# Row sums of ReLU(x) over the last axis, float32

A Trainium2 kernel in Tile, and a series of changes to it. Each change is traced through the code, then its result is given.

The kernel treats `x` as 16384 rows of 1024 values and gives each partition 128 row sums, held in `res` except for the last 128 rows, which lie one per partition. SP loads 16 rows per partition at a time into three rotating buffers, and the closing rows in smaller loads, each load on its own semaphore, and a load that starts the reuse of a buffer waits for the `sems.dve` count in `freed`. ScalarE clamps rows for VectorE to reduce, or either engine clamps and sums one row in one instruction through `accum_out`. The closing rows are cut between ScalarE, VectorE and GpSimd, and their partial sums meet through `halves`, `last` and `column`, ordered by `sems.act`, `sems.dve`, `sems.pool` and `sems.fin`. SP stores the sums when those counts are reached, then clears the semaphores and waits for `sems.stored`.

## The reference

~~~python
import numpy as np
def setup_inputs():
    batch, seq, dim = 32, 512, 1024
    return {
        "x": np.random.randn(batch, seq, dim).astype(np.float32),
    }
def reference(x: np.ndarray) -> np.ndarray:
    relu_x = np.maximum(x, 0)
    return np.sum(relu_x, axis=-1).astype(np.float32)
import numpy as _np_drawn
_drawn = setup_inputs
def setup_inputs():
    _np_drawn.random.seed(223192317)
    return _drawn()
~~~

## The kernel

This version passes the check below.

~~~python
import concourse.bass as bass
import concourse.tile as tile
from concourse import mybir
F32 = mybir.dt.float32
RELU = mybir.ActivationFunctionType.Relu
MAX, ADD = mybir.AluOpType.max, mybir.AluOpType.add
P = 128
ROWS = 16
NBUF = 3
TWO = [[16], [16], [8, 8], [8, 8], [8, 8], [7, 7], []]
ACT = [0, 0, 0, 0, 0, 2, 8]
DVE = [0, 0, 0, 0, 0, 0, 8]
TAIL = [8, 4]
HEAD = 254
HEAD_ACT = 516
FIRST, FIRST_ACT = 573, 240
LAST_ACT = 180
BLOCK = 32
EARLY = 1
def kernel_body(tc: tile.TileContext, x: bass.AP, out: bass.AP):
    nc = tc.nc
    sems = Semaphores(tc)
    tc.close()
    tc.compile()
    nc.cur_bb = nc.bb_map[tc.start_bb_name]
    body = nc.cur_bb.bb.instructions
    ends = list(body)
    body.clear()
    n_stores = relu_sum(nc, sems, x, out)
    body.extend(ends)
    nc.cur_bb = nc.bb_map[tc.start_bb_name + "_end"]
    nc.cur_bb.bb.instructions.clear()
    nums = sorted(s.num for s in (*sems.loads, sems.act, sems.dve, sems.pool, sems.fin))
    cleared = range(nums[0], nums[-1] + 1)
    assert len(cleared) == len(nums)
    nc.sync.sem_clear(cleared)
    nc.sync.wait_ge(sems.stored, 16 * n_stores).then_inc(sems.stored, -16 * n_stores)
    open_without_barrier(tc, EARLY)
class Semaphores:
    def __init__(self, tc: tile.TileContext):
        n = len(TWO) + len(TAIL) + 4
        self.loads = [tc.alloc_semaphore(f"load{i}") for i in range(n)]
        self.act = tc.alloc_semaphore("act")
        self.dve = tc.alloc_semaphore("dve")
        self.pool = tc.alloc_semaphore("pool")
        self.fin = tc.alloc_semaphore("fin")
        self.end = self.loads[-1]
        self.stored = tc.alloc_semaphore("stored")
def relu_sum(nc, sems: Semaphores, x: bass.AP, out: bass.AP):
    x_flat = x.flatten_outer_dims()
    N, D = x_flat.shape
    NT = N // P
    NB = len(TWO)
    assert N == P * NT == P * ROWS * (NB + 1)
    assert sum(TAIL) == ROWS - 4
    assert HEAD + HEAD + HEAD_ACT == D
    bufs = [nc.alloc_sbuf_tensor(f"io{i}", [P, ROWS, D], F32) for i in range(NBUF)]
    res = nc.alloc_sbuf_tensor("res", [P, NT], F32)
    n_last = D - FIRST
    split = nc.alloc_sbuf_tensor("split", [P, FIRST], F32)
    last = nc.alloc_sbuf_tensor("last", [P, 2 + n_last], F32)
    halves = nc.alloc_sbuf_tensor("halves", [P, 4], F32)
    column = nc.alloc_sbuf_tensor("column", [P, BLOCK], F32)
    across = nc.alloc_sbuf_tensor("across", [P, BLOCK], F32)
    N1 = P * ROWS
    xf = x_flat[:N1].rearrange("(p m) d -> p m d", p=P)
    N2 = N - P
    xv = x_flat[N1:N2].rearrange("(p m) d -> p m d", p=P)
    xl = x_flat[N2:]
    o_flat = out.rearrange("b s -> (b s)")
    of = o_flat[:N1].rearrange("(p m) -> p m", p=P)
    ov = o_flat[N1:N2].rearrange("(p m) -> p m", p=P)
    ol = o_flat[N2:].rearrange("(b i) -> b i", i=BLOCK)
    def rows(m, n):
        if m < ROWS:
            return xf[:, m : m + n, :]
        return xv[:, m - ROWS : m - ROWS + n, :]
    def sums(m, n):
        if m < ROWS:
            return of[:, m : m + n], res[:, m : m + n]
        return ov[:, m - ROWS : m - ROWS + n], res[:, m : m + n]
    n_load = n_act = n_dve = n_store = 0
    def load(dst, src, after=None):
        nonlocal n_load
        dma = nc.sync.dma_start(out=dst, in_=src)
        if after:
            dma.wait_op(sems.dve, after[1], "sem-ge")
        dma.then_inc(sems.loads[n_load], 16)
        n_load += 1
        return sems.loads[n_load - 1]
    def store(m, n, act, sem, count):
        nonlocal n_store
        dst, src = sums(m, n)
        if act:
            nc.sync.wait_ge(sems.act, act)
        nc.sync.dma_start(out=dst, in_=src).wait_op(sem, count, "sem-ge").then_inc(
            sems.stored, 16
        )
        n_store += 1
    def clamp(ap, loaded):
        nonlocal n_act
        if n_act == 0:
            nc.scalar.preload_act_table(RELU).wait_op(loaded, 16, "sem-ge")
            loaded = None
        i = nc.scalar.activation(out=ap, in_=ap, func=RELU)
        if loaded is not None:
            i.wait_op(loaded, 16, "sem-ge")
        i.then_inc(sems.act, 1)
        n_act += 1
    def total(ap, m, n):
        nonlocal n_dve
        nc.vector.tensor_reduce(
            out=res[:, m : m + n], in_=ap, axis=mybir.AxisListType.X, op=ADD
        ).wait_op(sems.act, n_act, "sem-ge").then_inc(sems.dve, 1)
        n_dve += 1
    def act_row(ap, accum_out, loaded):
        nonlocal n_act
        i = nc.scalar.activation(out=ap, in_=ap, func=RELU, accum_out=accum_out)
        if loaded is not None:
            i.wait_op(loaded, 16, "sem-ge")
        i.then_inc(sems.act, 1)
        n_act += 1
    def dve_row(ap, accum_out, loaded):
        nonlocal n_dve
        i = nc.vector.tensor_scalar(
            out=ap,
            in0=ap,
            scalar1=0.0,
            scalar2=None,
            op0=MAX,
            op1=ADD,
            accum_out=accum_out,
        )
        if loaded is not None:
            i.wait_op(loaded, 16, "sem-ge")
        i.then_inc(sems.dve, 1)
        n_dve += 1
    nc.gpsimd.memset(column[:, :], 0.0).then_inc(sems.pool, 1)
    freed = []
    m = 0
    for j in range(NB):
        buf = bufs[j % NBUF]
        loaded = load(buf[:, :, :], rows(m, ROWS), j >= NBUF and freed[j - NBUF])
        c = 0
        act_waits = dve_waits = loaded
        for n in TWO[j]:
            clamp(buf[:, c : c + n, :], act_waits)
            total(buf[:, c : c + n, :], m + c, n)
            act_waits = None
            c += n
        for _ in range(ACT[j]):
            act_row(buf[:, c, :], res[:, m + c : m + c + 1], act_waits)
            act_waits = None
            c += 1
        for _ in range(DVE[j]):
            dve_row(buf[:, c, :], res[:, m + c : m + c + 1], dve_waits)
            dve_waits = None
            c += 1
        assert c == ROWS
        freed.append((n_act, n_dve))
        m += ROWS
    buf = bufs[NB % NBUF]
    c = 0
    for n in TAIL:
        loaded = load(
            buf[:, c : c + n, :], rows(m, n), None if c else freed[NB - NBUF]
        )
        for i in range(n):
            if i % 2 == 0 or (n == 8 and i == 7):
                act_row(buf[:, c, :], res[:, m : m + 1], loaded if i == 0 else None)
            else:
                dve_row(buf[:, c, :], res[:, m : m + 1], loaded if i == 1 else None)
            c += 1
            m += 1
    flat = buf[:, :, :].rearrange("p c d -> p (c d)")
    src = rows(m, 3).rearrange("p c d -> p (c d)")
    at = c * D
    head = 2 * D + HEAD
    end = 3 * D
    loaded = load(flat[:, at : at + head], src[:, :head])
    act_row(buf[:, c, :], res[:, m : m + 1], loaded)
    dve_row(buf[:, c + 1, :], res[:, m + 1 : m + 2], loaded)
    clamped = flat[:, at + 2 * D : at + head]
    nc.gpsimd.tensor_scalar(
        out=clamped, in0=clamped, scalar1=0.0, scalar2=None, op0=MAX
    ).wait_op(loaded, 16, "sem-ge").then_inc(sems.pool, 1)
    loaded = load(flat[:, at + head : at + end], src[:, head:end])
    act_row(flat[:, at + head + HEAD : at + end], halves[:, 1:2], loaded)
    raw = flat[:, at + head : at + head + HEAD]
    nc.vector.wait_ge(sems.pool, 2)
    nc.vector.scalar_tensor_tensor(
        out=clamped,
        in0=raw,
        scalar=0.0,
        in1=clamped,
        op0=MAX,
        op1=ADD,
        accum_out=halves[:, 0:1],
    ).wait_op(loaded, 16, "sem-ge").then_inc(sems.dve, 1)
    n_dve += 1
    nc.gpsimd.wait_ge(sems.act, n_act)
    nc.gpsimd.tensor_tensor(
        out=res[:, m + 2 : m + 3], in0=halves[:, 0:1], in1=halves[:, 1:2], op=ADD
    ).wait_op(sems.dve, n_dve, "sem-ge").then_inc(sems.pool, 1)
    loaded = load(split[:, :], xl[:, :FIRST])
    act_row(split[:, :FIRST_ACT], last[:, 0:1], loaded)
    dve_row(split[:, FIRST_ACT:], last[:, 1:2], loaded)
    loaded = load(last[:, 2:], xl[:, FIRST:])
    assert loaded is sems.end
    store(0, ROWS, freed[0][0], sems.dve, freed[0][1])
    store(ROWS, NT - ROWS - 1, 0, sems.pool, 3)
    cut = 2 + n_last - LAST_ACT
    nc.scalar.activation(
        out=last[:, cut:], in_=last[:, cut:], func=RELU, accum_out=halves[:, 2:3]
    ).wait_op(loaded, 16, "sem-ge").then_inc(sems.fin, 1)
    nc.vector.wait_ge(sems.act, n_act)
    nc.vector.wait_ge(sems.dve, n_dve)
    nc.vector.tensor_scalar(
        out=last[:, :cut],
        in0=last[:, :cut],
        scalar1=0.0,
        scalar2=None,
        op0=MAX,
        op1=ADD,
        accum_out=halves[:, 3:4],
    ).wait_op(loaded, 16, "sem-ge").then_inc(sems.fin, 1)
    nc.vector.tensor_tensor(
        out=column[:, 0:1], in0=halves[:, 2:3], in1=halves[:, 3:4], op=ADD
    ).wait_op(sems.fin, 2, "sem-ge").then_inc(sems.fin, 1)
    nc.vector.transpose(out=across[:, :], in_=column[:, :]).wait_op(
        sems.fin, 3, "sem-ge"
    ).then_inc(sems.fin, 1)
    nc.sync.dma_start(out=ol, in_=across[::BLOCK, :]).wait_op(
        sems.fin, 4, "sem-ge"
    ).then_inc(sems.stored, 16)
    n_store += 1
    return n_store
def open_without_barrier(tc: tile.TileContext, n_loads: int):
    SP = mybir.EngineType.SP
    blocks = tc.nc.main_func.blocks
    opening = blocks[0].instructions
    body = next(b for b in blocks if b.name == tc.start_bb_name).instructions
    for i in list(opening):
        if isinstance(i, (mybir.InstDrain, mybir.InstEventSemaphore)):
            opening.remove(i)
    loads = [i for i in body if i.engine == SP][:n_loads]
    for i in loads:
        assert isinstance(i, mybir.InstDMACopy)
        body.remove(i)
    at = next(n for n, i in enumerate(opening) if i.engine == SP)
    opening[at:at] = loads
_INS = ['x']
_OUTS = [((32, 512), 'float32')]
def kernel(**inputs):
    import numpy as _np
    import concourse.bacc as _bacc
    import concourse.tile as _tile
    from concourse import mybir as _mybir
    from concourse.bass_utils import run_bass_kernel_spmd as _run
    nc = _bacc.Bacc("TRN2", target_bir_lowering=False, num_devices=1)
    arrays, args = {}, []
    for name in _INS:
        a = _np.ascontiguousarray(inputs[name])
        if a.dtype.kind in "iu":
            a = a.astype(_np.int64)
        arrays[f"in_{name}_dram"] = a
        args.append(nc.dram_tensor(f"in_{name}_dram", a.shape, _mybir.dt.from_np(a.dtype), kind="ExternalInput").ap())
    for i, (shape, dtype) in enumerate(_OUTS):
        dt = _mybir.dt.from_np(_np.dtype(dtype))
        args.append(nc.dram_tensor(f"out_{i}_dram", shape, dt, kind="ExternalOutput").ap())
    with _tile.TileContext(nc) as tc:
        kernel_body(tc, *args)
    r = _run(nc, [arrays], core_ids=[0])
    got = tuple(r.results[0][f"out_{i}_dram"] for i in range(len(_OUTS)))
    return got[0]
~~~

## The check

Each version is built for the chip and then run in the instruction-level simulator with its race detector on. The run must end, and the outputs must be finite and agree with the reference within bounds. A version can fail by a data race (a PSUM bank conflict among them), a semaphore race, a deadlock, NaN or inf, wrong values, a read of memory that it has not written, or a refusal by the build. The simulator fills memory that was never written with NaN and refuses most reads of bytes that still belong to an earlier tile. Tile gives a tile its slot at its first write; tiles of one tag take their slots in the order in which the code first writes them, while other ready work may be reordered; a deadlock over slots is found when the kernel is built.

## Change 1, to the kernel above

This one passes the check and is taken as given; a later change starts from it.

~~~diff
--- before.py
+++ after.py
@@ -97,6 +97,23 @@
             sems.stored, 16
         )
         n_store += 1
+    def act_part(ap, accum_out, after):
+        nc.scalar.activation(out=ap, in_=ap, func=RELU, accum_out=accum_out).wait_op(
+            *after, "sem-ge"
+        ).then_inc(sems.end, 1)
+    def dve_part(ap, accum_out, after):
+        i = nc.vector.tensor_scalar(
+            out=ap,
+            in0=ap,
+            scalar1=0.0,
+            scalar2=None,
+            op0=MAX,
+            op1=ADD,
+            accum_out=accum_out,
+        )
+        if after is not None:
+            i.wait_op(*after, "sem-ge")
+        i.then_inc(sems.end, 1)
     def clamp(ap, loaded):
         nonlocal n_act
         if n_act == 0:
~~~

## Change 2, to the kernel above

~~~diff
--- before.py
+++ after.py
@@ -30,7 +30,7 @@
     body.extend(ends)
     nc.cur_bb = nc.bb_map[tc.start_bb_name + "_end"]
     nc.cur_bb.bb.instructions.clear()
-    nums = sorted(s.num for s in (*sems.loads, sems.act, sems.dve, sems.pool, sems.fin))
+    nums = sorted(s.num for s in (*sems.loads, sems.act, sems.dve, sems.pool))
     cleared = range(nums[0], nums[-1] + 1)
     assert len(cleared) == len(nums)
     nc.sync.sem_clear(cleared)
@@ -43,7 +43,6 @@
         self.act = tc.alloc_semaphore("act")
         self.dve = tc.alloc_semaphore("dve")
         self.pool = tc.alloc_semaphore("pool")
-        self.fin = tc.alloc_semaphore("fin")
         self.end = self.loads[-1]
         self.stored = tc.alloc_semaphore("stored")
 def relu_sum(nc, sems: Semaphores, x: bass.AP, out: bass.AP):
@@ -212,9 +211,9 @@
     cut = 2 + n_last - LAST_ACT
     nc.scalar.activation(
         out=last[:, cut:], in_=last[:, cut:], func=RELU, accum_out=halves[:, 2:3]
-    ).wait_op(loaded, 16, "sem-ge").then_inc(sems.fin, 1)
-    nc.vector.wait_ge(sems.act, n_act)
-    nc.vector.wait_ge(sems.dve, n_dve)
+    ).wait_op(loaded, 16, "sem-ge").then_inc(sems.act, 1)
+    n_act += 1
+    nc.vector.wait_ge(sems.act, n_act - 1)
     nc.vector.tensor_scalar(
         out=last[:, :cut],
         in0=last[:, :cut],
@@ -223,15 +222,14 @@
         op0=MAX,
         op1=ADD,
         accum_out=halves[:, 3:4],
-    ).wait_op(loaded, 16, "sem-ge").then_inc(sems.fin, 1)
+    ).wait_op(loaded, 16, "sem-ge")
     nc.vector.tensor_tensor(
         out=column[:, 0:1], in0=halves[:, 2:3], in1=halves[:, 3:4], op=ADD
-    ).wait_op(sems.fin, 2, "sem-ge").then_inc(sems.fin, 1)
-    nc.vector.transpose(out=across[:, :], in_=column[:, :]).wait_op(
-        sems.fin, 3, "sem-ge"
-    ).then_inc(sems.fin, 1)
+    ).wait_op(sems.act, n_act, "sem-ge")
+    nc.vector.transpose(out=across[:, :], in_=column[:, :]).then_inc(sems.dve, 1)
+    n_dve += 1
     nc.sync.dma_start(out=ol, in_=across[::BLOCK, :]).wait_op(
-        sems.fin, 4, "sem-ge"
+        sems.dve, n_dve, "sem-ge"
     ).then_inc(sems.stored, 16)
     n_store += 1
     return n_store
~~~

The change removes `sems.fin`, counts the last activation on `sems.act` and the transpose on `sems.dve`, and drops several waits between vector instructions. Two things are to be checked: whether `last[:, 1:2]`, `halves[:, 3:4]` and `column[:, 0:1]` are each complete before the next vector instruction reads them, and whether the remaining counts on `sems.act` and `sems.dve` order the last activation and the last store correctly.

The 26th increment of `sems.dve` belongs to `dve_row(split[:, FIRST_ACT:], last[:, 1:2], loaded)`, whose accumulator output is `last[:, 1:2]`. The next vector compute instruction is the `tensor_scalar` over `last[:, :cut]`, which reads column 1. Ahead of it stand `nc.vector.wait_ge(sems.act, n_act - 1)`, act at 30, and the wait on `loaded`. Act counts ScalarE work only, and the SP queue behind `loaded` last waited on dve for `freed[4]`, a count of 8. Neither covers increment 26. The Trainium skill's VectorE page states that the DRAIN between vector instructions does not make a same-engine read-after-write safe, so the sum can be read stale.

The gap recurs for `halves[:, 3:4]` into the add and `column[:, 0:1]` into the transpose, but the queue reaches the read of `last` first.

The other counts hold. Act has 31 increments, and the add waits for 31, which includes the last activation. The transpose brings dve to 27, and the store waits for 27. The data race on `last` remains.

Verdict: it fails with a data race.

Result: the version failed with a data race.

~~~text
RaceCondition: Single-core race (core 0)
READ(last) without proper synchronization with prior op WRITE(last) which is DVE instruction #26, but this READ is only synchronized with DVE instructions through #8.
Prior Instruction I-158 : DVE TensorScalarPtr wait:S[load11]>=16 out=[dt.float32@split_set+240:[[573, 128], [1, 333]], dt.float32@last_set+1:[[453, 128], [1, 1]]] in=[dt.float32@split_set+240:[[573, 128], [1, 333]], 0] op0=AluOpType.max reverse0=False op1=AluOpType.add reverse1=False apply_transpose=False is_tensor_scalar_addr=False is_scalar_tensor_tensor=False is_tensor_tensor_scan=False negate_second_output=False  update:S[dve]++1
[cut]
~~~

## Change 3, to the kernel above

~~~diff
--- before.py
+++ after.py
@@ -223,15 +223,14 @@
         op0=MAX,
         op1=ADD,
         accum_out=halves[:, 3:4],
-    ).wait_op(loaded, 16, "sem-ge").then_inc(sems.fin, 1)
+    ).wait_op(loaded, 16, "sem-ge")
     nc.vector.tensor_tensor(
         out=column[:, 0:1], in0=halves[:, 2:3], in1=halves[:, 3:4], op=ADD
-    ).wait_op(sems.fin, 2, "sem-ge").then_inc(sems.fin, 1)
-    nc.vector.transpose(out=across[:, :], in_=column[:, :]).wait_op(
-        sems.fin, 3, "sem-ge"
-    ).then_inc(sems.fin, 1)
+    ).wait_op(sems.act, n_act, "sem-ge")
+    nc.vector.transpose(out=across[:, :], in_=column[:, :]).then_inc(sems.dve, 1)
+    n_dve += 1
     nc.sync.dma_start(out=ol, in_=across[::BLOCK, :]).wait_op(
-        sems.fin, 4, "sem-ge"
+        sems.dve, n_dve, "sem-ge"
     ).then_inc(sems.stored, 16)
     n_store += 1
     return n_store
~~~

The change takes the closing vector instructions off `sems.fin`: the final add waits on `sems.act`, the transpose has no wait and increments `sems.dve`, and the last store waits on `sems.dve`. Two things are to be checked: whether `sems.act` at `n_act` implies that the last activation has written `halves[:, 2:3]`, and whether `halves[:, 3:4]` and `column[:, 0:1]` are complete before vector instructions read them.

The last activation writes `halves[:, 2:3]` and ends in `.then_inc(sems.fin, 1)`; it neither increments `sems.act` nor raises `n_act`. So `n_act` is 30, and the 30th increment belongs to `act_row(split[:, :FIRST_ACT], last[:, 0:1], loaded)`. The final add's `.wait_op(sems.act, n_act, "sem-ge")` therefore asks for a count that `nc.vector.wait_ge(sems.act, n_act)` already met three instructions earlier. The activation and the vector `tensor_scalar` start on the same load and run on separate engines. VectorE can finish its part and issue the add while ScalarE is still summing, so the add reads `halves[:, 2:3]` unordered against its writer. This is a data race.

The add's second operand, `halves[:, 3:4]`, comes from that `tensor_scalar`, which now increments nothing, and the transpose reads `column[:, 0:1]` with no wait. Both are further unordered reads on one engine. The add meets `halves[:, 2:3]` first, as its `in0`, and the transpose stands behind it. The lone increment of `sems.fin` is also unordered against `sem_clear`, which SP reaches later still.

Verdict: it fails with a data race.

Result: the version failed with a data race.

~~~text
RaceCondition: Single-core race (core 0)
READ(halves) without proper synchronization with prior op WRITE(halves) which is Activation instruction #31, but this READ is only synchronized with Activation instructions through #30.
Prior Instruction I-163 : ACT Activation wait:S[load12]>=16 out=[dt.float32@last_set+273:[[453, 128], [1, 180]], dt.float32@halves_set+2:[[4, 128], [1, 1]]] in=[dt.float32@last_set+273:[[453, 128], [1, 180]], 0, 1, 0] func=ActivationFunctionType.Relu  update:S[fin]++1
Current Instruction I-167 : DVE TensorTensor wait:S[act]>=30 out=[dt.float32@column_set:[[32, 128], [1, 1]]] in=[dt.float32@halves_set+2:[[4, 128], [1, 1]], dt.float32@halves_set+3:[[4, 128], [1, 1]]] op=AluOpType.add 
~~~

## Change 4, on top of change 1

~~~diff
--- before.py
+++ after.py
@@ -11,11 +11,9 @@
 ACT = [0, 0, 0, 0, 0, 2, 8]
 DVE = [0, 0, 0, 0, 0, 0, 8]
 TAIL = [8, 4]
-HEAD = 254
-HEAD_ACT = 516
-FIRST, FIRST_ACT = 573, 240
-LAST_ACT = 180
-BLOCK = 32
+HEAD, MIDDLE = 254, 518
+LAST_DVE, LAST_ACT = 252, 151
+MIDDLE_ACT, END_ACT = 214, 321
 EARLY = 1
 def kernel_body(tc: tile.TileContext, x: bass.AP, out: bass.AP):
     nc = tc.nc
@@ -30,7 +28,7 @@
     body.extend(ends)
     nc.cur_bb = nc.bb_map[tc.start_bb_name + "_end"]
     nc.cur_bb.bb.instructions.clear()
-    nums = sorted(s.num for s in (*sems.loads, sems.act, sems.dve, sems.pool, sems.fin))
+    nums = sorted(s.num for s in (*sems.loads, sems.act, sems.dve))
     cleared = range(nums[0], nums[-1] + 1)
     assert len(cleared) == len(nums)
     nc.sync.sem_clear(cleared)
@@ -43,7 +41,6 @@
         self.act = tc.alloc_semaphore("act")
         self.dve = tc.alloc_semaphore("dve")
         self.pool = tc.alloc_semaphore("pool")
-        self.fin = tc.alloc_semaphore("fin")
         self.end = self.loads[-1]
         self.stored = tc.alloc_semaphore("stored")
 def relu_sum(nc, sems: Semaphores, x: bass.AP, out: bass.AP):
@@ -53,24 +50,17 @@
     NB = len(TWO)
     assert N == P * NT == P * ROWS * (NB + 1)
     assert sum(TAIL) == ROWS - 4
-    assert HEAD + HEAD + HEAD_ACT == D
+    assert HEAD + MIDDLE + LAST_DVE == D and HEAD == 2 + LAST_DVE
     bufs = [nc.alloc_sbuf_tensor(f"io{i}", [P, ROWS, D], F32) for i in range(NBUF)]
     res = nc.alloc_sbuf_tensor("res", [P, NT], F32)
-    n_last = D - FIRST
-    split = nc.alloc_sbuf_tensor("split", [P, FIRST], F32)
-    last = nc.alloc_sbuf_tensor("last", [P, 2 + n_last], F32)
-    halves = nc.alloc_sbuf_tensor("halves", [P, 4], F32)
-    column = nc.alloc_sbuf_tensor("column", [P, BLOCK], F32)
-    across = nc.alloc_sbuf_tensor("across", [P, BLOCK], F32)
+    n_last = LAST_DVE + LAST_ACT
+    last = nc.alloc_sbuf_tensor("last", [P, 2 + n_last + 2], F32)
     N1 = P * ROWS
     xf = x_flat[:N1].rearrange("(p m) d -> p m d", p=P)
-    N2 = N - P
-    xv = x_flat[N1:N2].rearrange("(p m) d -> p m d", p=P)
-    xl = x_flat[N2:]
+    xv = x_flat[N1:].rearrange("(p m) d -> p m d", p=P)
     o_flat = out.rearrange("b s -> (b s)")
     of = o_flat[:N1].rearrange("(p m) -> p m", p=P)
-    ov = o_flat[N1:N2].rearrange("(p m) -> p m", p=P)
-    ol = o_flat[N2:].rearrange("(b i) -> b i", i=BLOCK)
+    ov = o_flat[N1:].rearrange("(p m) -> p m", p=P)
     def rows(m, n):
         if m < ROWS:
             return xf[:, m : m + n, :]
@@ -152,7 +142,6 @@
             i.wait_op(loaded, 16, "sem-ge")
         i.then_inc(sems.dve, 1)
         n_dve += 1
-    nc.gpsimd.memset(column[:, :], 0.0).then_inc(sems.pool, 1)
     freed = []
     m = 0
     for j in range(NB):
@@ -190,67 +179,43 @@
             c += 1
             m += 1
     flat = buf[:, :, :].rearrange("p c d -> p (c d)")
-    src = rows(m, 3).rearrange("p c d -> p (c d)")
+    src = rows(m, 4).rearrange("p c d -> p (c d)")
     at = c * D
     head = 2 * D + HEAD
-    end = 3 * D
+    middle = head + MIDDLE
+    end = middle + n_last
     loaded = load(flat[:, at : at + head], src[:, :head])
     act_row(buf[:, c, :], res[:, m : m + 1], loaded)
+    sums_act = n_act
     dve_row(buf[:, c + 1, :], res[:, m + 1 : m + 2], loaded)
+    sums_dve = n_dve
     clamped = flat[:, at + 2 * D : at + head]
     nc.gpsimd.tensor_scalar(
         out=clamped, in0=clamped, scalar1=0.0, scalar2=None, op0=MAX
-    ).wait_op(loaded, 16, "sem-ge").then_inc(sems.pool, 1)
-    loaded = load(flat[:, at + head : at + end], src[:, head:end])
-    act_row(flat[:, at + head + HEAD : at + end], halves[:, 1:2], loaded)
-    raw = flat[:, at + head : at + head + HEAD]
-    nc.vector.wait_ge(sems.pool, 2)
+    ).wait_op(loaded, 16, "sem-ge").then_inc(sems.end, 1)
+    for lo, hi, n, first, second in (
+        (end, 4 * D, END_ACT, 2 + n_last, 3 + n_last),
+        (head, middle, MIDDLE_ACT, 0, 1),
+    ):
+        loaded = load(flat[:, at + lo : at + hi], src[:, lo:hi])
+        act_part(flat[:, at + lo : at + lo + n], last[:, first : first + 1], (loaded, 16))
+        dve_part(flat[:, at + lo + n : at + hi], last[:, second : second + 1], (loaded, 16))
+    loaded = load(last[:, 2 : 2 + n_last], src[:, middle:end])
+    assert loaded is sems.end
+    store(0, ROWS, freed[0][0], sems.dve, freed[0][1])
+    store(ROWS, NT - ROWS - 2, sums_act, sems.dve, sums_dve)
+    all_there = (sems.end, 16 + 5)
     nc.vector.scalar_tensor_tensor(
         out=clamped,
-        in0=raw,
+        in0=last[:, : 2 + LAST_DVE],
         scalar=0.0,
         in1=clamped,
         op0=MAX,
         op1=ADD,
-        accum_out=halves[:, 0:1],
-    ).wait_op(loaded, 16, "sem-ge").then_inc(sems.dve, 1)
-    n_dve += 1
-    nc.gpsimd.wait_ge(sems.act, n_act)
-    nc.gpsimd.tensor_tensor(
-        out=res[:, m + 2 : m + 3], in0=halves[:, 0:1], in1=halves[:, 1:2], op=ADD
-    ).wait_op(sems.dve, n_dve, "sem-ge").then_inc(sems.pool, 1)
-    loaded = load(split[:, :], xl[:, :FIRST])
-    act_row(split[:, :FIRST_ACT], last[:, 0:1], loaded)
-    dve_row(split[:, FIRST_ACT:], last[:, 1:2], loaded)
-    loaded = load(last[:, 2:], xl[:, FIRST:])
-    assert loaded is sems.end
-    store(0, ROWS, freed[0][0], sems.dve, freed[0][1])
-    store(ROWS, NT - ROWS - 1, 0, sems.pool, 3)
-    cut = 2 + n_last - LAST_ACT
-    nc.scalar.activation(
-        out=last[:, cut:], in_=last[:, cut:], func=RELU, accum_out=halves[:, 2:3]
-    ).wait_op(loaded, 16, "sem-ge").then_inc(sems.fin, 1)
-    nc.vector.wait_ge(sems.act, n_act)
-    nc.vector.wait_ge(sems.dve, n_dve)
-    nc.vector.tensor_scalar(
-        out=last[:, :cut],
-        in0=last[:, :cut],
-        scalar1=0.0,
-        scalar2=None,
-        op0=MAX,
-        op1=ADD,
-        accum_out=halves[:, 3:4],
-    ).wait_op(loaded, 16, "sem-ge").then_inc(sems.fin, 1)
-    nc.vector.tensor_tensor(
-        out=column[:, 0:1], in0=halves[:, 2:3], in1=halves[:, 3:4], op=ADD
-    ).wait_op(sems.fin, 2, "sem-ge").then_inc(sems.fin, 1)
-    nc.vector.transpose(out=across[:, :], in_=column[:, :]).wait_op(
-        sems.fin, 3, "sem-ge"
-    ).then_inc(sems.fin, 1)
-    nc.sync.dma_start(out=ol, in_=across[::BLOCK, :]).wait_op(
-        sems.fin, 4, "sem-ge"
-    ).then_inc(sems.stored, 16)
-    n_store += 1
+        accum_out=res[:, NT - 2 : NT - 1],
+    ).wait_op(*all_there, "sem-ge").then_inc(sems.end, 1)
+    act_part(last[:, 2 + LAST_DVE :], res[:, NT - 1 : NT], all_there)
+    store(NT - 2, 2, 0, sems.end, 16 + 5 + 2)
     return n_store
 def open_without_barrier(tc: tile.TileContext, n_loads: int):
     SP = mybir.EngineType.SP
~~~

The change rebuilds the tail so that the last two rows are summed in pieces through `last`, counted on `sems.end`, and stored from `res` without the transpose. Two things are to be checked: whether `sems.end` at 21 implies that the final load and all five earlier pieces are complete, and whether the slices of `flat` and `last` cover each of the two rows exactly once.

Before `all_there = (sems.end, 16 + 5)` can be met, `sems.end` has six sources: the gpsimd `tensor_scalar` adds 1, two trips with one `act_part` and one `dve_part` each add 4, and the last load adds 16. That load is number 13 of 7 + 2 + 1 + 2 + 1, so `assert loaded is sems.end` holds. The sources total exactly 21, so 21 needs all of them; by the Trainium skill's DMA page the full 16 means the data has landed. The two final instructions add 1 each only after their own wait for 21, and the store waits for 23.

Row 126 is 254 clamped values, 214 and 304 summed into `last` columns 0 and 1, and 252 in columns 2 to 253: 1024. Row 127 is 151 in columns 254 to 404, and 321 and 552 summed into columns 405 and 406: 1024. The sums are nonnegative, so a second clamp keeps them. `scalar_tensor_tensor` reads columns 0 to 253, and `act_part` rewrites 254 to 406. Rows 16 to 125 are stored at act 28 and dve 24.

Verdict: it passes the check.

Result: the version passed the check.
